# A change to a kernel

A Trainium2 kernel in Tile for eight cores. Each change is traced through the code before it is run; then its result is given, and at the end why.

## The inputs

From the reference program:

~~~python
D_MODEL = 1024
BATCH = 1
SEQ = 512
DEPTH = 1
GRID_W = 64
CTX_LEN = 256
NA_HEADS = 8
NA_HEAD_DIM = 64
NA_WIN_ROWS = 8
NA_WIN_COLS = 16
GDN_HEADS = 4
GDN_HEAD_DIM = 128
GDN_CONV = 5
GDN_CHUNK = 64
D_FF = 2816
N_MOD = 9
ROPE_THETA = 10000.0
LN_EPS = 1e-6
NORM_EPS = 1e-6
DEEPNORM_ALPHA = (2 * DEPTH) ** 0.25
DEEPNORM_BETA = (8 * DEPTH) ** -0.25
NA_W = NA_HEADS * NA_HEAD_DIM
GDN_W = GDN_HEADS * GDN_HEAD_DIM
IN_SIZES = (NA_W, NA_W, NA_W, 3 * GDN_W, GDN_W, 2 * GDN_HEADS, 2 * GDN_HEADS, D_MODEL, D_MODEL)
kernel_name = 'hybrid_natten_gdn_macaron_dit_layer'
_drawn_inputs = setup_float32
def setup_float32(seed: int = 0) -> dict:
    key = jax.random.key(0)
    ks = jax.random.split(key, 22)
    f32 = jnp.float32
    def nrm(k, shape, scale=1.0):
        return jax.random.normal(k, shape, f32) * scale
    n_in = sum(IN_SIZES)
    dt = jnp.exp(jax.random.uniform(ks[14], (DEPTH, 2, GDN_HEADS), f32, math.log(1e-3), math.log(1e-1)))
    return {
        'x': nrm(ks[0], (BATCH, SEQ, D_MODEL)),
        'c': nrm(ks[1], (BATCH, D_MODEL)),
        'ctx': nrm(ks[2], (BATCH, CTX_LEN, D_MODEL)),
        'c_ctx': nrm(ks[3], (D_MODEL,)),
        'w_ada': nrm(ks[4], (DEPTH, D_MODEL, N_MOD * D_MODEL), 0.5 * D_MODEL ** -0.5),
        'b_ada': nrm(ks[5], (DEPTH, N_MOD * D_MODEL), 0.02),
        'ln_g': 1.0 + nrm(ks[6], (DEPTH, 3, D_MODEL), 0.02),
        'ln_b': nrm(ks[7], (DEPTH, 3, D_MODEL), 0.02),
        'ffn1_w_in': nrm(ks[8], (DEPTH, D_MODEL, 2 * D_FF), D_MODEL ** -0.5),
        'ffn1_w_out': nrm(ks[9], (DEPTH, D_FF, D_MODEL), DEEPNORM_BETA * D_FF ** -0.5),
        'w_in': nrm(ks[10], (DEPTH, D_MODEL, n_in), D_MODEL ** -0.5),
        'na_rpb': nrm(ks[11], (DEPTH, NA_HEADS, 2 * NA_WIN_ROWS - 1, 2 * NA_WIN_COLS - 1), 0.1),
        'gdn_conv_w': nrm(ks[12], (DEPTH, GDN_CONV, 3 * GDN_W), GDN_CONV ** -0.5),
        'gdn_a_log': jnp.log(jax.random.uniform(ks[13], (DEPTH, 2, GDN_HEADS), f32, 1.0, 16.0)),
        'gdn_dt_bias': dt + jnp.log(-jnp.expm1(-dt)),
        'gdn_norm_w': 1.0 + nrm(ks[15], (DEPTH, GDN_HEAD_DIM), 0.02),
        'w_pa': nrm(ks[16], (DEPTH, NA_W, D_MODEL), NA_W ** -0.5),
        'w_pb': nrm(ks[17], (DEPTH, GDN_W, D_MODEL), GDN_W ** -0.5),
        'w_o': nrm(ks[18], (DEPTH, D_MODEL, D_MODEL), DEEPNORM_BETA * D_MODEL ** -0.5),
        'ffn2_w_in': nrm(ks[19], (DEPTH, D_MODEL, 2 * D_FF), D_MODEL ** -0.5),
        'ffn2_w_out': nrm(ks[20], (DEPTH, D_FF, D_MODEL), DEEPNORM_BETA * D_FF ** -0.5),
    }
def setup_float32(seed=0):
    import zlib
    import numpy as np
    out = dict(_drawn_inputs(seed))
    spreads = {}
    factors = {'ctx': 5.743,
     'c_ctx': 3.452,
     'b_ada': 7.221,
     'na_rpb': 8.0,
     'gdn_a_log': 5.941,
     'gdn_dt_bias': 3.325,
     'gdn_norm_w': 8.0}
    for name, (base, spread) in spreads.items():
        noise = np.random.default_rng([zlib.crc32(name.encode()), seed]).standard_normal(out[name].shape)
        drawn = base * np.exp(spread * noise) if base else spread * noise
        out[name] = __import__('jax').numpy.asarray(drawn.astype(out[name].dtype))
    for name, factor in factors.items():
        out[name] = (out[name] * factor).astype(out[name].dtype)
    return out
def setup_inputs():
    return {k: jnp.asarray(v).astype(jnp.bfloat16) for k, v in setup_float32(0).items()}
~~~

## The kernel

This version passes the check below. Parts that the changes do not touch are left out, as marked.

~~~python
import math
import numpy as np
import ml_dtypes
import concourse.bass as bass
from concourse import mybir
from concourse.libnrt import (
    PhysicalAddress,
    TRN2_NUM_CORES_PER_NODE as NODE,
    get_dma_mask_from_physical,
    logical_to_physical_core_id,
)
from contextlib import ExitStack
from concourse.kernels.custom_comms.operand import DstId, remote_transfer
BF = mybir.dt.bfloat16
F32 = mybir.dt.float32
A = mybir.AluOpType
AF = mybir.ActivationFunctionType
AX = mybir.AxisListType
GROUPS = [list(range(8))]
D = 1024
ALPHA = 2.0 ** 0.25
# ... lines 22 to 24 left out
def input_shard_spec():
    allc = ("core_a", "core_b", "hbm")
    quad = ("core_b", "hbm")
    return {
        "x": (None, "core_a", None),
        "ctx": (None, "core_a", None),
# ... lines 31 to 36 left out
def _consts():
# ... lines 38 to 45 left out
    before = [i[:, None] < i[None, :], i[:, None] > i[None, :]]
    m = np.zeros((2, 128, 2, 128), np.float32)
    linc = np.zeros((2, 128, 128), np.float32)
# ... lines 49 to 52 left out
        linc[d] = inc
# ... lines 54 to 67 left out
    mk = np.zeros((128, 3, 32), np.float32)
    kb = [0, 8, 24, 32]
    for q in range(4):
        for r in range(8):
            for x in range(16):
# ... lines 73 to 75 left out
                mk[r * 16 + x, (0, 1, 1, 2)[q]] = np.where((wk >= s) & (wk < s + 16), 0.0, NEG)
    parts = [("namask", mk), ("lvl", c.pop("lvl")), ("cossin", c.pop("cossin")), ("permT", c.pop("permT"))]
    c["pack"] = np.concatenate([p.astype(np.float32).reshape(128, -1) for _, p in parts], 1).astype(NPBF)
    del c["identf"]
    pmt = np.zeros((2, 128, 2, 128), np.float32)
    for q in range(2):
        r = np.arange(128)
        pmt[q, r, 0, (r + 64 * q) % 128] = 1.0
        own, other = 32 * q + np.arange(32), 32 - 32 * q + np.arange(32)
        pmt[q, other, 1, np.arange(32)] = 1.0
        pmt[q, 64 + np.arange(64), 1, 32 + np.arange(64)] = 1.0
        pmt[q, own, 1, 96 + np.arange(32)] = 1.0
# ... lines 88 to 93 left out
def kernel(tc, ins, outs, dbg=None):
    nc = tc.nc
    E = mybir.EngineType
    with tc.manual_schedule(engines={E.SP}):
        _body(tc, ins, outs, dbg)
def _body(tc, ins, outs, dbg):
    nc = tc.nc
    V, S, P, T, Y = nc.vector, nc.scalar, nc.gpsimd, nc.tensor, nc.sync
    ds = bass.ds
# ... lines 103 to 109 left out
    def behind(ins_, first):
        tc.add_manual_dep(ins_.ins, first.ins.name, NOSYNC, reason="activation table order")
        return ins_
    with ExitStack() as es:
        sb = es.enter_context(tc.sbuf_pool(name="sb", bufs=1))
        wp = es.enter_context(tc.sbuf_pool(name="wp", bufs=1))
        tp = es.enter_context(tc.sbuf_pool(name="tp", bufs=2))
        ps = es.enter_context(tc.psum_pool(name="ps", bufs=1))
        dr = es.enter_context(tc.tile_pool(name="dr", bufs=1, space=bass.MemoryType.DRAM))
        def tile(shape, dt, name, tag=None):
            return sb.tile(shape, dt, name=name, tag=tag or name)
        def tmp(shape, dt, name, bufs=2):
            return tp.tile(shape, dt, name=name, tag=name, bufs=bufs)
        def mm_ps(shape, dt=F32, name="mm"):
            return ps.tile(shape, dt, name=name, tag="mm", bufs=2)
        def acc_ps(shape, dt=F32, name="acc"):
            return ps.tile(shape, dt, name=name, tag="acc", bufs=3)
        def na_ps(shape, dt=F32, name="na"):
# ... lines 128 to 131 left out
        def yd(dst, src, after=None):
            d_ = Y.dma_start(out=dst, in_=src)
            if after is not None:
                tc.add_manual_dep(d_.ins, after.ins.name, SYNC, reason="keep the queue short before an exchange")
            return d_
        def warm(n, bank=None):
            w_ = (bank or na_ps)([128, 512], F32, "warm")
            for _ in range(n):
                T.matmul(w_[:].rearrange("p (a b) -> p a b", a=4), identb[:], identb[:].unsqueeze(1).to_broadcast([128, 4, 128]), start=True, stop=True)
        nstream = [0]
        def bcast_x(pairs, **kw):
            nstream[0] += 1
            with tc.collective(replica_groups=GROUPS, shared_outs=[d for d, _ in pairs], sems=1, stream=f"b{nstream[0]}") as cc:
# ... lines 145 to 147 left out
                cc.wait_inc(cc.sems[0], inc, acquire=[d for d, _ in pairs])
        def p2p(outs_, sends, own=False):
            nstream[0] += 1
            with tc.collective(replica_groups=GROUPS, shared_outs=outs_, sems=len(sends) + own, stream=f"p{nstream[0]}") as cc:
                cnts = []
                loc = dict(local_sem=cc.sems[len(sends)]) if own else {}
                srcs = {}
                for pi, mk in enumerate(sends):
                    cnt = set()
                    for arm in tc.SwitchCoreId([mybir.EngineType.Pool], n=4 * NODE):
# ... lines 158 to 160 left out
                        for rel, src, dst in mk(r):
                            pp = logical_to_physical_core_id((lg - r + (r ^ rel)) % NODE, arm.node_id_4 & 1, trn_type="TRN2")
                            pa = PhysicalAddress.from_phys(pp)
                            mask = get_dma_mask_from_physical(arm.pa.phys, pp)
                            n += bin(mask).count("1")
                            cc.remote_dma_fused(
                                [
                                    remote_transfer(
                                        dst_ids=[DstId(rid=arm.pa.rid, pnc=pa.pnc)],
# ... lines 170 to 178 left out
                        if own and pi == len(sends) - 1:
# ... lines 180 to 189 left out
        S.dma_start(out=cvec[:, 0:1], in_=ins["c"].rearrange("a p -> p a"))
        S.dma_start(out=cvec[:, 1:2], in_=ins["c_ctx"].rearrange("(p a) -> p a", a=1))
# ... lines 192 to 195 left out
        S.dma_start(out=badar[:], in_=ins["b_ada"][0].rearrange("(b p) -> b p", p=128))
        pid = Y.partition_id()
        par = pid % 2
        hh = pid // 2
        pq = hh % 2
        gidx = par * 4 + hh
        xt = [tile([128, D], BF, f"xt{i}") for i in range(3)]
        for i in range(2):
            yd(xt[i][:], ins["x"][0, ds(pq * 128 if i == 0 else 128 - pq * 128, 128), :])
        yd(wada[:, 0:2048], ins["w_ada"][0, :, 0:2048])
        for i in range(2):
            yd(xt[2][i * 64 : i * 64 + 64, :], ins["ctx"][0, ds(pq * 64 if i == 0 else 64 - pq * 64, 64), :])
        slots = tile([128, 2, 128], BF, "slots")
        yd(slots[:], K["slots"][ds(par, 1)].rearrange("o p a b -> p (o a) b"))
# ... lines 210 to 226 left out
        for i, v in enumerate((EPS, EPS / (ALPHA * ALPHA), -0.5 * math.log(128.0), 0.0, 128 * EPS * 4 * EPS)):
            V.memset(epsb[:, i : i + 1], v)
        FSEG = ((0, 0, 256), (768, 2816, 256), (256, 256, 448), (1024, 2816 + 256, 384), (704, 2816 + 640, 64))
        def ffn_in(name):
            w1 = wp.tile([128, 8, 1408], BF, name=name + "_w1", tag="w1")
            src = ins[name + "_w_in"][0].rearrange("(k p) n -> p k n", p=128)
            qd = (pid % 4) * 704
            def load(segs, after=None):
                for dst, o, n in segs:
                    yd(w1[:, :, dst : dst + n], src[:, :, ds(qd + o, n)], after)
                    after = None
            return w1, load
        def ffn_out(name, after=None):
            w2 = wp.tile([128, 6, D], BF, name=name + "_w2", tag="w2")
            src2 = ins[name + "_w_out"][0]
            yd(w2[:, 0:5, :], src2[0:640, :].rearrange("(k p) n -> p k n", p=128), after)
            yd(w2[64:128, 5, :], src2[640:704, :])
            m_ = P.memset(w2[0:64, 5, :], 0.0)
            if after is not None:
                tc.add_manual_dep(m_.ins, after.ins.name, SYNC, reason="keep the exchanges first on Pool")
            return w2
        def yload(name, shape, dt, src):
            t_ = tile(shape, dt, name)
            yd(t_[:], src)
            return t_
        def ln_rows(i, after=None):
            if i:
                t_ = tile([128, 2, 512], BF, f"lngb{i}", "lngb")
                for q, nm in enumerate(("ln_g", "ln_b")):
                    for h_ in range(2):
                        yd(t_[h_ * 64 : (h_ + 1) * 64, q, :], ins[nm][0, i, h_ * 512 : (h_ + 1) * 512].partition_broadcast(64), after)
                        after = None
                return t_
            t_ = tile([96, 2, D], BF, f"lngb{i}", "lngb")
            yd(t_[:, 0, :], ins["ln_g"][0, i].partition_broadcast(96), after)
            yd(t_[:, 1, :], ins["ln_b"][0, i].partition_broadcast(96))
            return t_
        w1a, load1 = ffn_in("ffn1")
        load1(FSEG[0:1])
        convr = yload("convr", [15, 128], BF, ins["gdn_conv_w"][0].rearrange("j (t n) -> (j t) n", t=3)[:, ds(hh * 128, 128)])
        rpbT = tile([63, 15], BF, "rpbT")
        P.memset(rpbT[:], 0.0)
        yd(rpbT[16:47, :], ins["na_rpb"][0].rearrange("h a b -> b h a")[:, ds(pid, 1), :].rearrange("b h a -> b (h a)"))
        def rsqrt_act(dst, src, eps_col, n, scale=1.0, fold=3):
            i_ = S.activation(dst, src, AF.Ln, bias=epsb[0:n, eps_col : eps_col + 1], scale=scale)
            if "lnexp" in st8:
                behind(i_, st8["lnexp"])
            S.activation(dst, dst, AF.Exp, scale=-0.5, bias=epsb[0:n, fold : fold + 1])
        ec = tile([128, 2], F32, "ec")
        V.tensor_scalar(out=ec[:], in0=cvec[:], scalar1=-80.0, scalar2=None, op0=A.max)
        S.activation(ec[:], ec[:], AF.Exp, scale=-1.0)
        lnmark = [None]
        st8 = {}
        def ln_stats(src_halves, n, eps_col, mid=None):
            st = tmp([128, 2, 6], F32, "st", bufs=3)
            for h_, s_ in enumerate(src_halves):
                V.bn_stats(out=st[0:n, h_, :], in_=s_)
                if mid and h_ == 0:
                    mid()
            mv = tmp([128, 2], F32, "mv", bufs=3)
            lnmark[0] = V.bn_aggr(out=mv[0:n, :], in_=st[0:n, :, :])
            rs = tmp([128, 1], F32, "rstd", bufs=3)
            rsqrt_act(rs[0:n, :], mv[0:n, 1:2], eps_col, n)
            return mv, rs
        modT = tile([128, 72, 2], F32, "modT")
        sts = [ln_stats([xt[0][:, 0:512], xt[0][:, 512:1024]], 128, 0)]
        V.tensor_scalar(out=ec[:], in0=ec[:], scalar1=1.0, scalar2=None, op0=A.add)
        V.reciprocal(ec[:], ec[:])
        sc = tile([128, 2], BF, "sc")
        V.tensor_tensor(out=sc[:], in0=ec[:], in1=cvec[:], op=A.mult)
        def norm0():
            nb = tmp([128, 1], F32, "nb")
            V.tensor_scalar(out=nb[:], in0=sts[0][0][:, 0:1], scalar1=sts[0][1][:, 0:1], scalar2=-1.0, op0=A.mult, op1=A.mult)
            S.activation(xn[0][:], xt[0][:], AF.Identity, scale=sts[0][1][:, 0:1], bias=nb[:, 0:1])
        xn = [tile([128, D], BF, f"xn{i}", ("x230", "x231", "x1")[i]) for i in range(3)]
        sts.append(ln_stats([xt[1][:, 0:512], xt[1][:, 512:1024]], 128, 0, norm0))
        bps = na_ps([128, 72], BF, "bps")
        T.transpose(bps[:], badar[:], identb[0:72, 0:72])
        badaT = tile([128, 72], F32, "badaT")
        def ada_mm(b0, b1, name):
            n = b1 - b0
            p_ = na_ps([128, n, 2], F32, "ada_ps")
            for b in range(b0, b1):
                T.matmul(p_[:, b - b0, :], wada[:, b * 128 : (b + 1) * 128], sc[:], start=True, stop=True)
            s_ = tile([128, n * 2], F32, name + "_s")
            mk_ = V.tensor_copy(s_[:], p_[:].rearrange("p a b -> p (a b)"))
            r_ = tile([128, 8, n * 2], F32, name + "_r", "yT" if n > 16 else None)
            bcast_x([(r_[:], s_[:])], repeat="R p f -> S p R f")
# ... lines 315 to 321 stand in the diff
        ytab = dr.tile([8, 63, 8], BF, name="ytab")
        rsrc = bass.AP(tensor=rpbT[:].tensor, offset=rpbT[:].offset + 7, ap=[list(rpbT[:].ap[0]), [-1, 8], [1, 8]])
        yd(ytab[:].rearrange("r p f -> p r f"), rsrc)
# ... lines 325 to 330 stand in the diff
        normw = yload("normw", [128, 1], BF, ins["gdn_norm_w"].rearrange("a p -> p a"))
        parity = yload("parity", [128, 1], F32, K["parity"][:, ds(par, 1)])
        linc = yload("linc", [128, 128], F32, K["linc"][ds(par, 1)].rearrange("o p b -> p (o b)"))
        dmask = yload("dmask", [128, 2, 128], BF, K["dmask"][ds(par, 1)].rearrange("o p a b -> p (o a) b"))
        pack = yload("pack", [128, 2144], BF, K["pack"][:])
        namask = pack[:, 0:96].rearrange("p (a b) -> p a b", a=3)
        lvl = pack[:, 96:992].rearrange("p (a b) -> p a b", a=7)
        cossin = pack[:, 992:2016].rearrange("p (a b) -> p a b", a=2)
        permT = pack[:, 2016:2144]
        bm = tile([128, 3, 256], BF, "bm")
        for q, sh in enumerate((0, -8, -16)):
            yd(bm[:, q, :], bass.AP(tensor=ytab[:].tensor, offset=(31 + sh) * 8, ap=[[504, 8], [-8, 16], [1, 256]]))
        gb_next = []
        winr = ins["w_in"][0].rearrange("(k p) n -> p k n", p=128)
# ... lines 345 to 351 stand in the diff
        def load_wg(g, h_, after):
            yd(wg[g][:, 4 * h_ : 4 * h_ + 4, :], winr[:, 4 * h_ : 4 * h_ + 4, 3600 + g * 1024 : 4624 + g * 1024], after)
        warm(6)
        V.tensor_copy(badaT[:], bps[:])
        sts.append(ln_stats([xt[2][:, 0:512], xt[2][:, 512:1024]], 128, 0))
# ... lines 357 to 366 stand in the diff
        for k in range(8):
            V.tensor_scalar(out=u0[:, k, 0:256], in0=xps[k][:, 0:256], scalar1=modT[:, 8 + k, 0:1], scalar2=modT[:, k, 0:1], op0=A.mult, op1=A.add)
            S.activation(u0[:, k, 256:384], xps[k][:, 256:384], AF.Identity, scale=modT[:, 8 + k, 1:2], bias=modT[:, k, 1:2])
        identf = tile([128, 128], F32, "identf")
        P.tensor_copy(identf[:], identb[:])
        def mask_bias(after):
            for q in range(3):
                i_ = P.tensor_tensor(
                    out=bm[:, q, :].rearrange("p (w i) -> p w i", i=8),
                    in0=bm[:, q, :].rearrange("p (w i) -> p w i", i=8),
                    in1=namask[:, q, :].unsqueeze(2).to_broadcast([128, 32, 8]),
                    op=A.add,
                )
                tc.add_manual_dep(i_.ins, after.ins.name, SYNC, reason="keep the exchanges first on Pool")
        PCS = ((0, 3), (3, 6), (6, 8))
        PCS2 = ((0, 4), (4, 6), (6, 8))
        def ffn(uk, w1, w2, n, gate_blk, name, sends, mid=None, own=None, pre=None):
            N = 4 * n
            hT = tile([128, 6, N], BF, name + "_hT", tag="hT")
            S.preload_act_table_set(SILU)
            P.memset(hT[0:64, 5, :], 0.0)
            t0_ = 0
            ko = (0, 4, 1, 5, 2, 6, 3, 7) if own else range(8)
            if own:
                t0_ = n
                po = [acc_ps([128, 6, n], F32, "po") for _ in range(2)]
                for g_, o in ((0, 0), (1, 768)):
                    for m in range(6 - g_):
                        c0 = o + m * 128 if m < 5 else 640
                        for k in ko:
                            T.matmul(po[g_][:, m, :], w1[:, k, c0 : c0 + 128], own(k), start=k == 0, stop=k == 7)
                slo = tile([128, 6, n], BF, "slo", "qA")
                S.activation(slo[:, 0:5, :], po[0][:, 0:5, :], AF.Silu)
                S.activation(slo[64:128, 5, :], po[0][0:64, 5, :], AF.Silu)
                V.tensor_tensor(out=hT[64:128, 5, 0:n], in0=slo[64:128, 5, :], in1=po[0][64:128, 5, :], op=A.mult)
# ... lines 402 to 411 stand in the diff
                    S.activation(sl[:], pa[:], AF.Silu)
                    V.tensor_tensor(out=hT[:, m, t0_:N], in0=sl[:], in1=pb[:], op=A.mult)
                else:
                    for k in ko:
                        T.matmul(pa[:], w1[:, k, 640:768], uk(k), start=k == 0, stop=k == 7)
                    sl = tmp([128, R], BF, "ffn_sl")
                    S.activation(sl[64:128, :], pa[0:64, :], AF.Silu)
                    V.tensor_tensor(out=hT[64:128, m, t0_:N], in0=sl[64:128, :], in1=pa[64:128, :], op=A.mult)
                if mid:
                    mid(m)
            S.preload_act_table_set(LNEXP)
            yT = tile([128, 4, 8, n], BF, name + "_yT", tag="yT")
            pyo = []
            r0, r1 = (n, N) if own else (64, 352)
            mine = [(0, 64)] if own else [(0, 64), (352, 384)]
            def own_down(a):
                pyo.append((mm_ps if pre and a else acc_ps)([128, 4, n], F32, "pyo"))
                for k in range(6):
                    for j in range(4):
                        m = (4 * a + j) // 2 + 4 * (j % 2) if own else 4 * a + j
                        o = 0
                        for c0, c1 in mine:
                            T.matmul(
                                pyo[a][:, j, o : o + c1 - c0], w2[:, k, m * 128 : (m + 1) * 128], hT[:, k, c0:c1],
                                start=k == 0 and j == 0 and o == 0, stop=k == 5, skip_group_check=True,
                            )
                            o += c1 - c0
            def own_gate(a):
                if own:
                    for h_ in range(2):
                        m0 = gate_blk + 4 * h_ + 2 * a
                        g_ = modT[:, m0 : m0 + 2, 0:1].to_broadcast([128, 2, n])
                        V.tensor_tensor(out=yT[:, 0, 4 * a + h_ : 4 * a + 4 : 2, :], in0=pyo[a][:, h_::2, :], in1=g_, op=A.mult)
                else:
                    for t0, t1, e in ((0, 64, 0), (64, 96, 1)):
                        g_ = modT[:, gate_blk + 4 * a : gate_blk + 4 * a + 4, e : e + 1].to_broadcast([128, 4, t1 - t0])
                        V.tensor_tensor(out=yT[:, 0, 4 * a : 4 * a + 4, t0:t1], in0=pyo[a][:, :, t0:t1], in1=g_, op=A.mult)
            if pre:
                pre()
            own_down(0)
            for j in range(8):
                m = j if n > 64 else j // 2 + 4 * (j % 2)
                py = (mm_ps if j % 2 else na_ps)([128, r1 - r0], F32, "py")
                for k in range(6):
                    T.matmul(py[:], w2[:, k, m * 128 : (m + 1) * 128], hT[:, k, r0:r1], start=k == 0, stop=k == 5)
                for c0, c1, t0, t1, e in ((0, 192, 0, 64, 0), (192, 288, 64, 96, 1)) if not own else ((0, R, 0, n, 0),):
                    src = py[:, c0:c1].rearrange("p (s t) -> p s t", t=t1 - t0)
                    s0 = 1
                    g_ = modT[:, gate_blk + m, e : e + 1]
                    if j % 2:
                        V.tensor_scalar(out=yT[:, s0:, j, t0:t1], in0=src, scalar1=g_, scalar2=None, op0=A.mult)
                    else:
# ... lines 464 to 469 stand in the diff
            own_down(1)
            own_gate(1)
            return yT, rT
        def residual_start(xres_, n):
            hold["z"] = z = [acc_ps([96, 512], F32, "z") for _ in range(2)]
            for h_ in range(2):
                T.matmul(z[h_][0:n, :], identb[0:n, 0:n], xres_[0:n, h_ * 512 : (h_ + 1) * 512], start=True, stop=False, skip_group_check=True)
        def residual(n, parts):
            pcs = PCS if len(parts) > 1 else ((0, 8),)
            z = hold["z"]
            todo = [(p_, k) for p_ in parts[:1] for k in range(8)] + [(p_, k) for a, b in pcs for p_ in parts[1:] for k in range(a, b)]
            if parts[1:]:
                todo = todo[:4] + todo[8:26] + todo[4:8] + todo[26:]
            last = {}
            for i_, (p_, k) in enumerate(todo):
                last[k // 4] = i_
            for i_, (p_, k) in enumerate(todo):
                mk_ = T.matmul(
                    z[k // 4][0:n, (k % 4) * 128 : (k % 4 + 1) * 128],
                    p_(k),
                    identb[:],
                    start=False,
                    stop=last[k // 4] == i_,
                    skip_group_check=True,
                )
                if i_ == 17:
                    hold["zm"] = mk_
            return [z[0][0:n, :], z[1][0:n, :]]
        def post_ln(z, n, dst, done=None, first=None):
            mv, rs = ln_stats(z, n, 1)
            if first:
                first(mv)
            gb = gb_next.pop()
            zn = tile([96, D], BF, "zn", "sha")
            nb = tmp([128, 1], F32, "nb")
            h0, h1 = slice(0, 512), slice(512, 1024)
            V.scalar_tensor_tensor(out=zn[0:n, h0], in0=z[0], scalar=mv[0:n, 0:1], in1=gb[0:n, 0, h0], op0=A.subtract, op1=A.mult)
            V.tensor_scalar(out=nb[0:n, :], in0=mv[0:n, 0:1], scalar1=rs[0:n, 0:1], scalar2=-1.0, op0=A.mult, op1=A.mult)
            S.activation(zn[0:n, h1], z[1], AF.Identity, scale=rs[0:n, 0:1], bias=nb[0:n, 0:1])
            V.scalar_tensor_tensor(out=dst[0:n, h0], in0=zn[0:n, h0], scalar=rs[0:n, 0:1], in1=gb[0:n, 1, h0], op0=A.mult, op1=A.add)
            if done:
                done(0)
            V.tensor_tensor(out=zn[0:n, h1], in0=zn[0:n, h1], in1=gb[0:n, 0, h1], op=A.mult)
            V.tensor_tensor(out=dst[0:n, h1], in0=zn[0:n, h1], in1=gb[0:n, 1, h1], op=A.add)
            if done:
                done(1)
        def mod_T(xsrc, n, blk, uT_out):
            halves = [xsrc[0:n, 0:512], xsrc[0:n, 512:1024]]
            mv, rs = ln_stats(halves, n, 0)
            xm = tile([96, D], BF, "xm", "shb")
            for h_ in range(2):
                hs = slice(h_ * 512, h_ * 512 + 512)
                V.tensor_scalar(out=xm[0:n, hs], in0=halves[h_], scalar1=mv[0:n, 0:1], scalar2=rs[0:n, 0:1], op0=A.subtract, op1=A.mult)
            for h_ in range(2):
                warm(2)
                pss = [(na_ps if h_ else mm_ps)([128, 2, n], BF, f"t_ps{q}") for q in "vs"]
                for k in range(4):
                    T.transpose(pss[k % 2][:, k // 2, :], xm[0:n, (4 * h_ + k) * 128 : (4 * h_ + k + 1) * 128], identb[0:n, 0:n])
                for k in range(4):
                    kk = 4 * h_ + k
# ... lines 530 to 536 stand in the diff
        def residual2(xs_, parts):
            nz = 2 if parts[1:] else 1
            w = 512 // nz
            z = []
            todo = [(p_, c) for p_ in parts[:1] for c in range(4)] + [(p_, c) for a, b in PCS2 for p_ in parts[1:] for c in range(a // 2, b // 2)]
            if parts[1:]:
                todo = todo[:2] + todo[4:10] + todo[10:13] + todo[2:4] + todo[13:]
            last = {c * 128 // w: i_ for i_, (p_, c) in enumerate(todo)}
            for i_, (p_, c) in enumerate(todo):
                q = c * 128 // w
                if q == len(z):
                    z.append(acc_ps([128, w], F32, "z"))
                    for j_, (l_, r_) in enumerate(xs_):
                        T.matmul(z[q][:], l_, r_[:, q * w : (q + 1) * w], start=j_ == 0, stop=False, skip_group_check=True)
                o = c * 128 - q * w
                T.matmul(z[q][:, o : o + 128], p_(c), identb[:], start=False, stop=i_ == last[q], skip_group_check=True)
            return z
        def ln_stats2(srcs, eps_col):
            st = tmp([128, 2, 6], F32, "st", bufs=3)
            for i_, src in enumerate(srcs):
                V.bn_stats(out=st[:, i_, :], in_=src)
            mv = tmp([128, 2], F32, "mv", bufs=3)
            lnmark[0] = V.bn_aggr(out=mv[:], in_=st[:, 0 : len(srcs), :])
            pm = acc_ps([128, 3], F32, "pm")
            T.matmul(pm[:, 0:1], st8["dif"][:], mv[:, 0:1], start=True, stop=True)
            T.matmul(pm[:, 1:3], st8["avgf"][:], mv[:], start=True, stop=True)
            m2 = tmp([128, 3], F32, "m2")
            V.tensor_tensor(out=m2[:], in0=pm[:], in1=st8["epsr"][:, eps_col, :], op=A.add)
            rs = tmp([128, 1], F32, "rstd", bufs=3)
            i_ = S.activation(rs[:], m2[:, 0:1], AF.Ln, scale=m2[:, 0:1], bias=m2[:, 2:3])
            S.activation(rs[:], rs[:], AF.Exp, scale=-0.5, bias=epsb[:, 3:4])
            return m2, rs
        def post_ln2(z, dst, done=None):
            m2, rs = ln_stats2([z_[:] for z_ in z], 1)
            gb = gb_next.pop()
            zn = tile([128, 512], BF, "zn", "sha")
            for i_, z_ in enumerate(z):
                cs_ = slice(i_ * 512 // len(z), (i_ + 1) * 512 // len(z))
                V.scalar_tensor_tensor(out=zn[:, cs_], in0=z_[:], scalar=m2[:, 1:2], in1=gb[:, 0, cs_], op0=A.subtract, op1=A.mult)
            n = 1 if done is None else 2
            for q in range(n):
                cs_ = slice(q * 512 // n, (q + 1) * 512 // n)
                V.scalar_tensor_tensor(out=dst[:, cs_], in0=zn[:, cs_], scalar=rs[:, 0:1], in1=gb[:, 1, cs_], op0=A.mult, op1=A.add)
                if done:
                    done(q)
        def mod_T2(xsrc, blk, uT_out):
            m2, rs = ln_stats2([xsrc[:]], 0)
            xm = tile([128, 512], BF, "xm", "shb")
            V.tensor_scalar(out=xm[:], in0=xsrc[:], scalar1=m2[:, 1:2], scalar2=rs[:, 0:1], op0=A.subtract, op1=A.mult)
            warm(6)
            pss = [mm_ps([128, 2, 128], BF, "t_psv"), na_ps([128, 2, 128], BF, "t_pss")]
            for c in range(4):
                T.transpose(pss[c % 2][:, c // 2, :], xm[:, c * 128 : (c + 1) * 128], identb[:])
            for c in range(4):
                for h_ in range(2):
                    k = c + 4 * h_
                    t_ps = pss[c % 2][:, c // 2, h_ * 64 : (h_ + 1) * 64]
                    s_, b_ = modT[:, blk + 8 + k, 0:1], modT[:, blk + k, 0:1]
                    if c % 2 == 0 or c == 3 and h_ == 0:
                        V.tensor_scalar(out=uT_out[:, 2 * c + h_, :], in0=t_ps, scalar1=s_, scalar2=b_, op0=A.mult, op1=A.add)
                    else:
                        S.activation(uT_out[:, 2 * c + h_, :], t_ps, AF.Identity, scale=s_, bias=b_)
        def sends1(yT, rT, a, b):
            slot = lambda r, d: 1 if d == 1 else 2 + ((r ^ d) & 1)
            return lambda r: [(d, yT[:, slot(r, d), a:b, :], rT[:, d - 1, a:b, :]) for d in (1, 2, 3)]
        def sends2(yT, rT, a, b):
            return lambda r: [(d, yT[:, d, a:b, :], rT[:, d - 1, a:b, :]) for d in (1, 2, 3)]
        nea = tile([128, 1], F32, "nea")
        wabp = tile([128, 8, 16], BF, "wabp")
        hold = {}
        diag = tile([128, 15, 128], BF, "diag")
        def mid1(m):
            if m == 0:
                cps = acc_ps([128, 15], BF, "cps")
                T.transpose(cps[:], convr[:], identb[0:15, 0:15])
                convc = tile([128, 15], F32, "convc")
                V.tensor_copy(convc[:], cps[:])
                for q in range(15):
# ... lines 615 to 630 stand in the diff
        S.activation(nea[:], alog[:, 0:1], AF.Exp)
        V.tensor_scalar(out=nea[:], in0=nea[:], scalar1=-1.0, scalar2=None, op0=A.mult)
        for f in range(2):
            V.tensor_copy(
                wabp[:, :, f * 8 : f * 8 + 8].rearrange("p k (h d) -> p k h d", h=4),
                wab[:, :, f * 8 : f * 8 + 8].rearrange("p k (d h) -> p k h d", d=2),
            )
        z = residual(96, [lambda k: yT[:, 0, k, :]] + [(lambda k, d=d: rT[:, d, k, :]) for d in range(3)])
        warm(24)
        x1 = tile([96, D], BF, "x1")
        load_wg(0, 0, hold["zm"])
        load_wg(0, 1, None)
        load_wg(1, 0, None)
        post_ln(z, 96, x1)
        dump("x1", x1[:])
        u2 = tile([128, 2, 8, 96], BF, "u2", "u")
        mod_T(x1, 96, 24, u2[:, 0])
        p2p([u2[:, 1, q : q + 4, :] for q in (0, 4)], [lambda r, q=q: [(1, u2[:, 0, q : q + 4, :], u2[:, 1, q : q + 4, :])] for q in (0, 4)], True)
        dump("u2", u2[:])
        warm(3)
        abp = na_ps([16, 96], F32, "abp")
        for k in range(8):
            T.matmul(abp[:], wabp[:, k, :], u2[:, 0, k, :], start=k == 0, stop=k == 7)
        abs_ = tile([16, 2, 96], BF, "abs")
        V.tensor_copy(abs_[:, 0, :], abp[:])
        V.tensor_tensor(out=abs_[:, 1, :], in0=abp[:], in1=abs_[:, 0, :], op=A.subtract)
        abl = tile([2, 2, 512], BF, "abl")
        abc = tile([2, 2, 256], BF, "abc")
        bcast_x(
            [(d_[:].rearrange("p e (r t) -> p e r t", r=8), abs_[:, :, t0:t1]) for d_, t0, t1 in ((abl, 0, 64), (abc, 64, 96))],
            rearrange="R (f S) e t -> S f e R t",
        )
        sg = tile([128, 2, 8, 64], BF, "sg")
        def gate(g):
            gp = na_ps([128, 8, 64], F32, "gp")
            for m in range(8):
                for k in range(8):
                    mk_ = T.matmul(gp[:, m, :], wg[g][:, k, m * 128 : (m + 1) * 128], u2[:, 0, k, 0:64], start=k == 0, stop=k == 7)
                if m == 5:
                    load_wg(1, 1, mk_)
            return lambda: S.activation(sg[:, g], gp[:], AF.Tanh, scale=0.5)
        gate0 = gate(0)
        recv = {}
        snda = wp.tile([128, 3, 8, 192], BF, name="snda", tag="w2")
        def pj(t, j, eng, bank=mm_ps):
            pp = bank([128, 192], F32, "pp")
            for k in range(8):
                T.matmul(
                    pp[:].rearrange("p (a b) -> p a b", a=2), wq[:, k, t * 512 + j * 128 : t * 512 + (j + 1) * 128], u2[:, :, k, :], start=k == 0, stop=k == 7
                )
            src = pp[:].unsqueeze(1).to_broadcast([128, 2, 192])
            dst = snda[:, t, 2 * j : 2 * j + 2, :]
            return V.tensor_copy(dst, src) if eng == 0 else S.activation(dst, src, AF.Copy)
        def a2a(t):
            rcv = tile([128, 8, 192], BF, f"rcv{t}", ("yT", "hT", "rT")[t])
            bcast_x([(rcv[:], snda[:, t])], rearrange="R p S f -> S p R f")
            recv[t] = rcv
        for j in range(4):
            pj(1, j, j % 2)
        a2a(1)
        gps = na_ps([128, 6, 2], F32, "gps")
# ... lines 692 to 696 left out
        V.tensor_scalar(out=sx[:, 0, :], in0=gps[:, :, 0], scalar1=alog[:, 1:2], scalar2=None, op0=A.add)
        V.tensor_scalar(out=sx[:, 1, :], in0=gps[:, :, 1], scalar1=-1.0, scalar2=None, op0=A.mult)
        sabs = tile([128, 2, 6], F32, "sabs")
        V.tensor_scalar(out=sabs[:], in0=sx[:], scalar1=-1.0, scalar2=None, op0=A.mult)
        wq_mark = V.tensor_tensor(out=sabs[:], in0=sabs[:], in1=sx[:], op=A.min)
        load_wq(2, wq_mark)
# ... lines 703 to 710 left out
        V.tensor_scalar(out=ser[:], in0=sabs[:], scalar1=-0.25, scalar2=1.0 / 3.0, op0=A.mult, op1=A.add)
        V.tensor_tensor(out=ser[:], in0=ser[:], in1=sabs[:], op=A.mult)
# ... lines 713 to 715 left out
        V.tensor_scalar(out=small[:], in0=sabs[:], scalar1=2.0 ** -6, scalar2=None, op0=A.is_lt)
        V.copy_predicated(w1p[:], small[:], ser[:])
        sp = tile([128, 2, 6], F32, "sp")
        V.scalar_tensor_tensor(out=sp[:], in0=sx[:], scalar=0.0, in1=w1p[:], op0=A.max, op1=A.add)
        gg = tile([128, 6], F32, "gg")
        V.tensor_scalar(out=gg[:], in0=sp[:, 0, :], scalar1=nea[:, 0:1], scalar2=None, op0=A.mult)
        pj(0, 1, 1)
        pj(0, 2, 1, acc_ps)
        flat4 = lambda t_: t_.rearrange("p a b -> p (a b)")
        cs = lambda c: slice(c * 128, (c + 1) * 128)
        def conv(t, res):
# ... lines 727 to 746 left out
            for lo, n, src in parts:
                cp = na_ps([128, 512], F32, "cp")
# ... lines 749 to 762 left out
        def rope(s_, name, res, eng=None):
            h_ = tile([128, 512], BF, name)
            res["h"] = h_
            pr_ = na_ps([128, 512], F32, "pr_")
# ... lines 767 to 774 left out
        def run_all(g_):
            for _ in g_:
# ... lines 777 to 785 left out
        def decay(lo, hi, col):
            n = hi - lo
            rb = acc_ps([128, 4, 128], F32, "rb")
# ... lines 789 to 798 left out
        Gps = na_ps([128, 2, 6], F32, "Gps")
# ... lines 800 to 805 left out
        V.tensor_tensor(out=R1[:], in0=G[:, 0, :], in1=sp[:, 1, :], op=A.subtract)
        nG = tile([128, 6], F32, "nG")
        V.tensor_scalar(out=nG[:], in0=G[:, 0, :], scalar1=-1.0, scalar2=None, op0=A.mult)
        ev = tile([128, 4, 6], F32, "ev")
        V.tensor_tensor(out=ev[:, 0, :], in0=G[:, 1, :], in1=G[:, 0, :], op=A.subtract)
        V.tensor_copy(ev[:, 1, :], G[:, 1, :])
        V.tensor_copy(ev[:, 2, :], R1[:])
        V.tensor_scalar(out=ev[:, 3, :], in0=sp[:, 1, :], scalar1=-1.0, scalar2=-math.log(2.0), op0=A.mult, op1=A.add)
# ... lines 814 to 829 left out
        for _ in gk:
# ... lines 831 to 834 left out
        V.tensor_scalar(out=ebw, in0=ebw, scalar1=-1.0, scalar2=None, op0=A.mult)
        kTl = rr_["h"]
        ssk = acc_ps([128, 6], F32, "ssk")
# ... lines 838 to 840 left out
        kk = {}
        for lo, hi in ((4, 6), (0, 4)):
            kk[lo] = na_ps([128, 4, 128], F32, "kk")
            for c in range(lo, hi):
                T.matmul(kk[lo][:, c - lo, :], kch(c), kch(c), start=True, stop=True)
        for _ in gr:
# ... lines 847 to 850 left out
        V.tensor_scalar(out=ssc[:], in0=ssk[:], scalar1=4 * EPS, scalar2=None, op0=A.add)
# ... lines 852 to 854 left out
        V.tensor_scalar(out=rk2n[:], in0=rk2[:], scalar1=-1.0, scalar2=None, op0=A.mult)
# ... lines 856 to 866 left out
        for lo, hi in ((4, 6), (0, 4)):
            for c in range(lo, hi):
                V.scalar_tensor_tensor(out=NT[:, c, :], in0=kk[lo][:, c - lo, :], scalar=rk2n[:, c : c + 1], in1=E1[:, c, :], op0=A.mult, op1=A.mult)
                if c % 2:
                    V.tensor_tensor(out=N0[:, c - 1 : c + 1, :], in0=NT[:, c - 1 : c + 1, :], in1=lvl[:, 0:1, :].to_broadcast([128, 2, 128]), op=A.mult)
        V.tensor_tensor(out=etail, in0=rk2[:], in1=etail, op=A.mult)
# ... lines 873 to 882 left out
        def na_prep():
# ... lines 884 to 886 left out
            kv = tile([128, 2, 64, 8], BF, "kvA", "xres")
# ... lines 888 to 899 left out
            na["pe"] = tile([128, 4, 512], BF, "pe", "yT")
# ... lines 901 to 903 left out
        def na_vn(g0):
            idx = list(range(g0, min(g0 + 4, len(starts) + 2)))
            vp = na_ps([128, 4, 128], BF, "vp")
# ... lines 907 to 917 left out
        def na_stage(q, st_):
            pe, pts = na["pe"][:, q, :], na["pts"][:, q % 2]
            if st_ == 0:
                sc_ = na_ps([128, 512], F32, "sc_")
# ... lines 922 to 926 left out
                V.reduce_max(out=mx[:], in_=sc_[:], axis=AX.X)
# ... lines 928 to 934 left out
            elif st_ == 1:
                V.reciprocal(nst[q][:], nst[q][:])
                V.tensor_scalar(out=pe, in0=pe, scalar1=nst[q][:, 0:1], scalar2=None, op0=A.mult)
            elif st_ == 2:
                pt = na_ps([128, 4, 128], BF, "pt")
# ... lines 940 to 942 left out
            else:
                op2 = na_ps([128, 128], F32, "op2")
# ... lines 945 to 958 left out
        def moved(t_, f, l):
            b = 1 << l
            v = t_[:, f].rearrange("p c (k two b) -> p (c k) two b", two=2, b=b)
            return v[:, :, ds(apars[f], 1), :]
        def xp_step(l, g):
            xp = mm_ps([128, 2, 128], F32, "xp")
# ... lines 965 to 978 left out
        def tp_first(g):
            Tp = acc_ps([128, 2, 2, 128], F32, "Tp")
# ... lines 981 to 1004 left out
        def load_merge(after):
# ... lines 1006 to 1008 left out
            yd(st8["wz"], winr[:, :, 3072:3584], after)
            for i_, nm in enumerate(("w_pa", "w_pb")):
                yd(st8["wpab"][:, i_], ins[nm][0].rearrange("(k p) n -> p k n", p=128))
            wo_ = wp.tile([128, 8, D], BF, name="wo", tag="wg0")
            st8["wo"] = wo_
            yd(wo_[:], ins["w_o"][0].rearrange("(k p) n -> p k n", p=128))
# ... lines 1015 to 1018 left out
        def gate_g(g):
            gp = acc_ps([128, 8, 64], F32, "gp")
# ... lines 1021 to 1027 left out
        def gate_z():
            zp = acc_ps([128, 4, 64], F32, "zp")
# ... lines 1030 to 1040 left out
        V.tensor_scalar(out=ry[:].bitcast(I32), in0=ssc[:].bitcast(I32), scalar1=1, scalar2=None, op0=A.logical_shift_right)
        V.tensor_scalar(out=ry[:].bitcast(I32), in0=ry[:].bitcast(I32), scalar1=-1.0, scalar2=float(0x5F3759DF), op0=A.mult, op1=A.add)
        for _ in range(3):
# ... lines 1044 to 1049 left out
        def kn_mm():
            st8["kn"] = kn = na_ps([128, 6, 128], BF, "kn")
# ... lines 1052 to 1057 left out
        def vn_mm():
            st8["vn"] = vn = na_ps([128, 6, 128], BF, "vn")
# ... lines 1060 to 1063 left out
        def filler_q():
# ... lines 1065 to 1069 left out
            rbC = na_ps([128, 4, 128], F32, "rbC")
# ... lines 1071 to 1078 left out
            qk = na_ps([128, 4, 128], F32, "qk")
# ... lines 1080 to 1090 left out
            ssq = na_ps([1, 512], F32, "ssq")
# ... lines 1092 to 1096 left out
            bcast_x([(ssq_r[:], ssq_s[:].rearrange("p (s t) -> p s t", s=8))], rearrange="R p S f -> S p R f")
# ... lines 1098 to 1132 left out
        spA = acc_ps([128, 4, 128], F32, "spA")
        spB = acc_ps([128, 128], F32, "spB")
# ... lines 1135 to 1137 left out
        def up_mm(g):
            up = mm_ps([128, 2, 256], F32, "up")
# ... lines 1140 to 1142 left out
        def ap_mm(lo, hi):
            ap_ = mm_ps([128, 4, 128], F32, "ap_")
# ... lines 1145 to 1148 left out
        def scan_src(s_):
            cr = cregs[order[s_]]
            T.matmul(slot_(s_), flat(kt)[:, ds(cr * 128, 128)], flat(uw)[:, ds(cr * 256, 128)], start=s_ in (0, 4), stop=True, skip_group_check=True)
        def scan_step(s_):
            dst = Sb[:] if s_ == 0 else S_all[:, s_ - 1, :]
            if s_ > 0:
                prev = Sb[:] if s_ == 1 else S_all[:, s_ - 2, :]
                T.matmul(slot_(s_), flat(AT)[:, ds(cregs[order[s_]] * 128, 128)], prev, start=False, stop=True, skip_group_check=True)
            V.tensor_copy(dst, slot_(s_))
        def na_rest():
            yield
            for q, st_ in ((2, 0), (0, 1), (2, 4), (1, 1), (0, 2), (3, 0), (2, 1), (0, 5), (3, 4)):
                if st_ == 0:
                    na_sc(q)
                elif st_ == 4:
                    na_exp(q)
                elif st_ == 5:
# ... lines 1166 to 1172 left out
        def fillx(n, lanes=1):
            for _ in range(n):
# ... lines 1175 to 1214 left out
        with tc.high_priority():
            wps = mm_ps([128, 512], F32, "wps")
            for c in range(4):
                T.matmul(wps[:, cs(c)], uw[:, c, 128:256], aT[:, c, :], start=True, stop=True)
            op_ = mm_ps([128, 512], F32, "op_")
# ... lines 1220 to 1224 left out
        with tc.high_priority():
            for c in range(4):
                T.matmul(op_[:, cs(c)], flat(S_all[:])[:, ds(cregs["l", c] * 128, 128)], Qp[:, cs(c)], start=False, stop=True, skip_group_check=True)
# ... lines 1228 to 1230 left out
        bcast_x([(ob_r[:], ob_s[:].rearrange("p (s t) -> p s t", s=8))], rearrange="R p S f -> S p R f")
# ... lines 1232 to 1241 left out
        V.tensor_tensor(out=ob[:], in0=ob_r[:, 0::2, :], in1=ob_r[:, 1::2, :], op=A.add)
# ... lines 1243 to 1246 left out
        warm(2, acc_ps)
        obq = tile([128, 4, 64], BF, "obq")
        V.tensor_tensor(out=obq[:], in0=ob[:], in1=ob[:], op=A.mult)
        na_do(3, 2)
        na_do(2, 3)
        warm(1, acc_ps)
        oss = mm_ps([128, 256], F32, "oss")
        T.matmul(oss[:], onesb[:], obq[:].rearrange("p a b -> p (a b)"), start=True, stop=False)
        T.matmul(oss[:].rearrange("p (a b) -> p a b", a=4), qeps[:], st8["ssq"][:, 0::2, :], start=False, stop=True)
        V.scalar_tensor_tensor(out=zs[:], in0=zs[:], scalar=1.0, in1=st8["zp"][:], op0=A.add, op1=A.mult)
# ... lines 1257 to 1259 left out
        bcast_x([(oa_r[:], na["oa_s"][:])], rearrange="R p S f -> S p R f")
        V.tensor_scalar(out=zs[:], in0=zs[:], scalar1=normw[:, 0:1], scalar2=0.5, op0=A.mult, op1=A.mult)
        orr = tile([128, 256], F32, "orr", "sh1")
        rsqrt_act(orr[:], oss[:], 4, 128, scale=1.0 / 128.0)
        V.tensor_tensor(out=ob[:], in0=ob[:], in1=zs[:], op=A.mult)
        obg = tile([128, 4, 64], BF, "obg")
        V.tensor_tensor(out=obg[:].rearrange("p a b -> p (a b)"), in0=ob[:].rearrange("p a b -> p (a b)"), in1=orr[:], op=A.mult)
        warm(5, acc_ps)
        ybp = mm_ps([128, 8, 64], F32, "ybp")
# ... lines 1269 to 1286 left out
        V.tensor_tensor(out=oa[:], in0=oa_r[:, 0::2, :], in1=oa_r[:, 1::2, :], op=A.add)
        yb = tile([128, 8, 64], BF, "yb", "sha")
        V.tensor_tensor(out=yb[:], in0=ybp[:], in1=sg[:, 1], op=A.mult)
        ym = tile([128, 8, 64], BF, "ym", "qA")
        for h_ in range(2):
            hm = slice(4 * h_, 4 * h_ + 4)
            yap = mm_ps([128, 4, 64], F32, "yap")
# ... lines 1294 to 1302 left out
        y2p = [acc_ps([128, 4, 64], F32, "y2p") for _ in range(2)]
# ... lines 1304 to 1311 left out
        for h_ in range(2):
            V.tensor_tensor(out=y2[:, :, h_, :], in0=y2p[h_][:], in1=modT[:, 40 + 4 * h_ : 44 + 4 * h_, 0:1].to_broadcast([128, 4, 64]), op=A.mult)
# ... lines 1314 to 1330 left out
        tc.add_manual_dep(pm_.ins, lnmark[0].ins.name, SYNC, reason="keep the exchanges first on Pool")
        w2b = st8["w2b"]
        yT2, rT2 = ffn(lambda k: u3[:, 1:4, 2 * (k % 4) + k // 4, :], w1b, w2b, 64, 64, "f2", sends2, own=lambda k: u3[:, 0, 2 * (k % 4) + k // 4, :])
# ... lines 1334 to 1340 left out
        with tc.collective(replica_groups=GROUPS, shared_outs=[frs[:]], sems=3, stream=f"g{nstream[0]}") as cc:
            def done(q):
                fr_ = frs[:, q]
                for arm in tc.SwitchCoreId([mybir.EngineType.Pool], n=4 * NODE):
# ... lines 1345 to 1347 left out
                    pa = PhysicalAddress.from_phys(pp)
                    if r:
                        mask = get_dma_mask_from_physical(arm.pa.phys, pp)
                        cc.remote_dma_fused(
                            [
                                remote_transfer(
                                    dst_ids=[DstId(rid=arm.pa.rid, pnc=pa.pnc)],
# ... lines 1355 to 1364 left out
                    else:
                        n = 0
                        for j in range(1, 8):
                            pq_ = logical_to_physical_core_id((lg + j) % NODE, arm.node_id_4 & 1, trn_type="TRN2")
                            n += bin(get_dma_mask_from_physical(pq_, arm.pa.phys)).count("1")
# ... lines 1370 to 1380 left out
~~~

## The check

Each version is built for the chip and then run in the instruction-level simulator with its race detector on. The run must end, and the outputs must be finite and agree with the reference within bounds. A version can fail by a data race, a semaphore race, a deadlock, NaN or inf, wrong values, a read of memory that it has not written, or a refusal by the build. The simulator fills memory that was never written with NaN and refuses most reads of bytes that still belong to an earlier tile. Tile gives a tile its slot at its first write; tiles of one tag take their slots in the order in which the code first writes them, while other ready work may be reordered; a deadlock over slots is found when the kernel is built. The race detector takes semaphore waits and drains, with what follows from them, as order. Queue order serves between TensorE's matmuls and transposes, except in the row-tile case below; on another engine it does not order a compute instruction's write after an earlier compute instruction's read, whatever the distance. It also counts as data races, when nothing orders them, two engines on one PSUM bank and 32-partition quadrant, reads included; two matmuls from different row tiles of one tiling mode into one bank and quadrant; and two Pool instructions in which different Q7 cores both read or both write the same 16 partitions, the cores being counted from each operand's start partition. A wait on an engine's compute instruction covers its earlier compute instructions. Most reads of SBUF or PSUM bytes last written under another tensor's name are refused, padding included.

## Change 1, to the kernel above

~~~diff
--- before.py
+++ after.py
@@ -315,7 +315,7 @@
             return r_, mk_
         def ada_fin(b0, b1, r_, badaT):
             m_ = modT[:, b0:b1, :]
-            V.reduce_sum(out=m_.rearrange("p a b -> p (a b)"), in_=r_[:].rearrange("p r f -> p f r"), axis=AX.X)
+            V.reduce_sum(out=m_.rearrange("p a b -> p (a b)"), in_=r_.rearrange("p r f -> p f r"), axis=AX.X)
             V.tensor_tensor(out=m_, in0=m_, in1=badaT[:, b0:b1].unsqueeze(2).to_broadcast([128, b1 - b0, 2]), op=A.add)
         r0_, a0_mark = ada_mm(0, 16, "ada0")
         load1(FSEG[1:5], a0_mark)
@@ -325,6 +325,9 @@
         yd(wada[:, 2048:5632], ins["w_ada"][0, :, 2048:5632])
         yd(wada[:, 5632:9216], ins["w_ada"][0, :, 5632:9216])
         w2a = ffn_out("ffn1")
+        xres = tile([96, D], BF, "xres")
+        yd(xres[0:64, :], ins["x"][0, ds((pid % 4) * 64, 64), :])
+        yd(xres[64:96, :], ins["ctx"][0, ds((pid % 4) * 32, 32), :])
         alog = tile([128, 2], BF, "alog")
         yd(alog[:, 0:1], ins["gdn_a_log"][0].rearrange("a b -> (a b)")[ds(gidx, 1)].partition_broadcast(128))
         yd(alog[:, 1:2], ins["gdn_dt_bias"][0].rearrange("a b -> (a b)")[ds(gidx, 1)].partition_broadcast(128))
@@ -345,7 +348,6 @@
         wq = wp.tile([128, 8, 1536], BF, name="wq", tag="wq")
         wab = wp.tile([128, 8, 16], BF, name="wab", tag="wab")
         yd(wab[:], winr[:, :, 3584:3600])
-        xres = tile([96, D], BF, "xres")
         def load_wq(t, after):
             yd(wq[:, :, t * 512 : (t + 1) * 512], winr[:, :, ds(1536 - par * 1536 + t * 512, 512)], after)
         wg = [wp.tile([128, 8, D], BF, name=f"wg{g}", tag=f"wg{g}") for g in range(2)]
@@ -357,10 +359,10 @@
         for j in (1, 2):
             mv, rs = sts[j]
             V.tensor_scalar(out=xn[j][:], in0=xt[j][:], scalar1=mv[:, 0:1], scalar2=rs[:, 0:1], op0=A.subtract, op1=A.mult)
-        ada_fin(0, 16, r0_, badaT)
+        ada_fin(0, 16, r0_[:], badaT)
         V.tensor_scalar(out=modT[:, 8:16, :], in0=modT[:, 8:16, :], scalar1=1.0, scalar2=None, op0=A.add)
         u0 = tile([128, 8, 384], BF, "u0", "u")
-        xps = [(mm_ps if k < 2 else acc_ps if k < 5 else na_ps)([128, 384], BF, "xt_ps") for k in range(8)]
+        xps = [(mm_ps if k < 2 else na_ps if k < 5 else acc_ps)([128, 384], BF, "xt_ps") for k in range(8)]
         for i in range(3):
             for k in range(8):
                 T.transpose(xps[k][:, i * 128 : (i + 1) * 128], xn[i][:, k * 128 : (k + 1) * 128], (slots[:, 0, :], identb[:], slots[:, 1, :])[i])
@@ -402,10 +404,19 @@
                 V.tensor_tensor(out=hT[:, 0:5, 0:n], in0=slo[:, 0:5, :], in1=po[1][:, 0:5, :], op=A.mult)
             R = N - t0_
             for m in range(6):
-                pa = mm_ps([128, R], F32, "pa")
+                if own or m > 1:
+                    pa = mm_ps([128, R], F32, "pa")
+                elif m == 0:
+                    pas = [mm_ps([128, R], F32, "pa") for _ in range(2)]
+                    for k in ko:
+                        for q in range(2):
+                            T.matmul(pas[q][:], w1[:, k, q * 128 : (q + 1) * 128], uk(k), start=k == 0, stop=k == 7)
                 if m < 5:
                     pb = na_ps([128, R], F32, "pb")
-                    for p_, o in ((pa, 0), (pb, 768)):
+                    if not own and m < 2:
+                        pa = pas[m]
+                    todo = ((pa, 0), (pb, 768)) if own or m > 1 else ((pb, 768),)
+                    for p_, o in todo:
                         for k in ko:
                             T.matmul(p_[:], w1[:, k, o + m * 128 : o + (m + 1) * 128], uk(k), start=k == 0, stop=k == 7)
                     sl = tmp([128, R], BF, "ffn_sl")
@@ -464,6 +475,8 @@
                         S.activation(yT[:, s0:, j, t0:t1], src, AF.Copy, scale=g_)
                 if j == 0:
                     own_gate(0)
+                if mid and j in (0, 2):
+                    mid(6 + j // 2)
             rT = tile([128, 3, 8, n], BF, name + "_rT", tag="rT")
             pcs = PCS if n > 64 else PCS2
             p2p([rT[:, :, a:b, :] for a, b in pcs], [sends(yT, rT, a, b) for a, b in pcs], True)
@@ -530,7 +543,7 @@
                     t_ps = pss[k % 2][:, k // 2, :]
                     for t0, t1, e in ((0, 64, 0), (64, 96, 1))[: 2 if n > 64 else 1]:
                         s_, b_ = modT[:, blk + 8 + kk, e : e + 1], modT[:, blk + kk, e : e + 1]
-                        if k % 2 == 0 or k % 4 == 3 and e:
+                        if k % 2 == 0 or kk == 7 and e:
                             V.tensor_scalar(out=uT_out[:, kk, t0:t1], in0=t_ps[:, t0:t1], scalar1=s_, scalar2=b_, op0=A.mult, op1=A.add)
                         else:
                             S.activation(uT_out[:, kk, t0:t1], t_ps[:, t0:t1], AF.Identity, scale=s_, bias=b_)
@@ -615,16 +628,18 @@
                     P.tensor_scalar(out=diag[:, q, :], in0=identb[:], scalar1=convc[:, q : q + 1], scalar2=None, op0=A.mult)
             if m == 2:
                 hold["r1"], hold["mk"] = ada_mm(16, 72, "ada1")
-                yd(xres[0:64, :], ins["x"][0, ds((pid % 4) * 64, 64), :], hold["mk"])
-                yd(xres[64:96, :], ins["ctx"][0, ds((pid % 4) * 32, 32), :])
-                load_wq(1, None)
+                load_wq(1, hold["mk"])
                 load_wq(0, None)
                 gb_next.append(ln_rows(0))
             if m == 4:
-                ada_fin(16, 72, hold["r1"], badaT)
+                ada_fin(16, 24, hold["r1"][:, :, 0:16], badaT)
+                V.tensor_scalar(out=modT[:, 16:24, :], in0=modT[:, 16:24, :], scalar1=0.5 / ALPHA, scalar2=None, op0=A.mult)
+            if m == 6:
+                ada_fin(24, 72, hold["r1"][:, :, 16:112], badaT)
+            if m == 7:
                 for b0 in (32, 56):
                     hold["fin"] = V.tensor_scalar(out=modT[:, b0 : b0 + 8, :], in0=modT[:, b0 : b0 + 8, :], scalar1=1.0, scalar2=None, op0=A.add)
-                for b0, f in ((16, 0.5 / ALPHA), (40, 1.0 / ALPHA), (64, 0.5 / ALPHA)):
+                for b0, f in ((40, 1.0 / ALPHA), (64, 0.5 / ALPHA)):
                     V.tensor_scalar(out=modT[:, b0 : b0 + 8, :], in0=modT[:, b0 : b0 + 8, :], scalar1=f, scalar2=None, op0=A.mult)
         yT, rT = ffn(lambda k: u0[:, k, :], w1a, w2a, 96, 16, "f1", sends1, mid1, pre=lambda: residual_start(xres, 96))
         mask_bias(hold["fin"])
~~~

### Trace

1. The hunks, in order.
 - `ada_fin` calls `r_.rearrange` instead of `r_[:].rearrange`, so it now takes an access pattern.
 - `xres` (tag "xres", [96, 1024] BF) and its two loads move up, just behind `ffn_out("ffn1")`; the old declaration goes.
 - `ada_fin(0, 16, r0_[:], badaT)` follows the new form. In `xps`, tags "na" and "acc" swap: k 2–4 take na, k 5–7 take acc.
 - `ffn`: without `own`, m 0 and 1 get their `pa` as two "mm" tiles, filled in one interleaved loop.
 - `ffn`: `mid(6)` runs after j 0 and `mid(7)` after j 2 of the down projection.
 - `mod_T`: one Vector/Scalar choice changes from `k % 4 == 3 and e` to `kk == 7 and e`.
 - `mid1`: xres loads go, `load_wq(1)` takes `hold["mk"]`, and the finish of modT is split over m 4, 6 and 7.

2. `ada_fin` shapes. `ada_mm(16, 72)` has n = 56, so `r_` is [128, 8, 112]. The slice `[:, :, 0:16]` holds blocks 16–23 at two columns each, against output `modT[:, 16:24, :]`, 16 values. The slice 16:112 holds 96 columns, against 24:72, 48 × 2 = 96. The first call passes 8 × 32 for 16 blocks. Every caller now passes an AP, and the reduce is fp32 in SBUF. These agree.

3. Values of modT. Blocks 16–23 are reduced, biased and multiplied by 0.5/ALPHA at m 4. Blocks 24–71 are reduced at m 6; at m 7 blocks 32–39 and 56–63 get +1, 40–47 the factor 1/ALPHA, 64–71 the factor 0.5/ALPHA. Each block is scaled once, as before. Is a block read before its finish in program order? ffn1 has `gate_blk` 16, so `own_gate(0)` reads 16–19 and the `py` gates read 16–23, all after m 4. `hold["fin"]` is set at m 7, and `mask_bias(hold["fin"])` comes after `ffn`. Closed.

4. `xres`. Rows 0–63 come from x and 64–95 from ctx, so `xres_[0:n, ...]` with n = 96 finds every row written under that name. Its first write is now earlier, but the only other printed tile of that tag is `kvA`, much later. Does the SP queue, kept in written order, gain a wait that could stall it? The two loads have no `after` and a fresh slot, so no. The removed `hold["mk"]` wait sat on the first xres DMA; it now sits on `load_wq(1, hold["mk"])`, the next DMA in that block, and `load_wq(0, None)` still follows it on SP.

5. `xps` banks. Each tile is [128, 384] BF, 768 bytes, one bank. The i-outer loop keeps all eight alive: mm 2, na 3, acc 3. The definition of `na_ps` is partly left out, but the earlier form also had three na tiles alive (k 5–7), and 2 + 3 + 3 fills eight banks. Earlier na users `bps`, `ada_ps` and `warm` are read or finished before: `V.tensor_copy(badaT[:], bps[:])` stands after `warm(6)`, and `mk_` copies `ada_ps`. The evacuation reads each `xps[k]` on both Vector and Scalar; a pair on one bank is serialised, and that pairing is the same for any tag. Closed.

6. Interleaved `pa`. At m 0 two mm tiles are first written, after `xps[0]` and `xps[1]` have been evacuated. Each is 384 × 4 = 1536 bytes and has its own 2 KiB bank. The Trainium skill's PSUM page says `first_mm` clears bits over the bank holding the output and only that bank, so the two open groups do not disturb each other. Columns are q*128 to q*128 + 128, thus 0–255, which `FSEG[0]` loaded.
 - m 0: `pa = pas[0]`, todo is only `(pb, 768)`.
 - m 1: the outer `if` takes no branch, then `pa = pas[1]`, and again only pb runs.
 - m 2: a new mm tile needs the slot of `pas[0]`, which the `sl` activation of m 0 has read; m 3 needs that of `pas[1]`, read at m 1.
 - m 5: `m > 1`, so `pa` is fresh for the `else` branch.
Between `pas` and their readers, `mid1(0)` takes an acc tile only. With `own`, all m take the old path. `ko` is a range and can be walked again. Closed.

7. Tag "yT". `ada_mm` names its result's tag `"yT" if n > 16 else None`, so `hold["r1"]` sits in slot "yT" of pool `sb`, which has bufs=1. `ffn` writes its own `yT`, tag "yT", first at j 0 by `S.activation(yT[:, s0:, j, ...])`, and then in `own_gate(0)`. Now `mid(6)`, after those in the text, reads r1 again: `ada_fin(24, 72, hold["r1"][:, :, 16:112], badaT)`. Is that a cycle over the slot? The first write of `yT` must wait for the release of r1, and the release depends on all readers of r1, the late one included.

8. What does the late reduce wait on? It reads r1, filled by the broadcast of m 2, and writes `modT[:, 24:72, :]`. It reads nothing of `yT`. The j 0 gate reads block 16 and `own_gate(0)` reads blocks 16–19; in bytes per partition that is 128–159, while the reduce writes 192–575. The ranges are disjoint, so no write-after-read edge joins them by overlap. The add after it reads the same blocks and `badaT`, written long before. Vector is not in `manual_schedule(engines={E.SP})`, so ready Vector work may go ahead of the blocked `own_gate(0)`. The reduce is then issued, r1 is released, and `yT` gets the slot. No TensorE or Pool step needed for the broadcast stands behind `yT`: the sends of m 2 precede it on every core, and the `p2p` sends come later. The order r1 then `yT` is that of their first writes. The cycle does not close under byte-range dependences; it would if the tracker treated all of modT as one unit. Nothing printed shows such coarse tracking.

9. Could the late read find `yT` data instead? The release waits for all accessors of r1, so the first `yT` write is ordered after the reduce by a semaphore. The remote writes into r1 are complete before it, by `cc.wait_inc(..., acquire=...)`. No race and no stale read.

10. `mid(7)` at j 2 is Vector work on modT, needing only `mid(6)`. In ffn2 the call passes no `mid`, so `if mid and j in (0, 2)` is skipped. `mid1` has no branch that 6 or 7 would repeat.

11. `mod_T`. For k = 3, h_ 0, e = 1 the piece t 64–96 goes from Vector to Scalar with the same `s_`, `b_`: `AF.Identity` with scale and bias pointers in fp32 SBUF. Values are alike. The odd tile is then shared by two engines only at kk = 7, where same-bank accesses are serialised.

12. Weighing. Shapes, scaling, banks and queue order hold. The riskiest new access is the late read of r1 after `yT`'s first write in the text; it closes because the reduce into `modT[:, 24:72, :]` needs nothing that waits for `yT` and Vector may take it first. What remains is a slot deadlock at build should the scheduler not lift it. The forecast is a pass.

Verdict before the run: it passes the check (chance of passing: 70 in 100).

### Result

The version deadlocked.

~~~text
concourse.bass_interp.DeadlockException: Deadlock detected!
Tile avgf_8617 (needed by I-8618, InstTensorTensor from kernel.py::1288) is waiting for a slot of tag 'linc' of pool 'sb' (bufs=1); all of that tag's slots are held by linc_236.
Tile f1_yT_539 (needed by I-602, InstTensorTensor from kernel.py::459) is waiting for a slot of tag 'yT' of pool 'sb' (bufs=1); all of that tag's slots are held by ada1_r_470.
Tile py_646 (needed by I-647, InstMatmult from kernel.py::467) is waiting for a slot of tag 'mm' of pool 'ps' (bufs=2); all of that tag's slots are held by py_606, py_628.
If the tiles on a line above must be live at the same time, raise bufs= for their tag or give some of them another tag.
Core 0, ins I-601, InstActivation from kernel.py::475 deadlocked waiting for instruction I-600, InstActivation from kernel.py::475 to start in instruction I-601
Core 0, ins I-603, InstTensorTensor from kernel.py::459 deadlocked waiting for instruction I-602, InstTensorTensor from kernel.py::459 to start in instruction I-603
Core 0, ins I-604, InstTensorReduce from kernel.py::318 deadlocked waiting for instruction I-603, InstTensorTensor from kernel.py::459 to start in instruction I-604
Core 0, ins I-605, InstTensorTensor from kernel.py::319 deadlocked waiting for instruction I-604, InstTensorReduce from kernel.py::318 to complete in instruction I-605
Core 0, ins I-613, InstTensorScalarPtr from kernel.py::473 deadlocked waiting for instruction I-605, InstTensorTensor from kernel.py::319 to start in instruction I-613
Core 0, ins I-614, InstTensorScalarPtr from kernel.py::473 deadlocked waiting for instruction I-613, InstTensorScalarPtr from kernel.py::473 to start in instruction I-614
Core 0, ins I-622, InstActivation from kernel.py::475 deadlocked waiting for instruction I-601, InstActivation from kernel.py::475 to start in instruction I-622
[cut]
~~~

## Trying a fix

Steps 7 and 12 named this cycle: f1_yT_539, needed by I-602, wants the slot of ada1_r_470; its reader I-604 waits for I-603, behind I-602. Step 8's reordering did not happen. r1 needs a slot first rewritten after mid(6): "rT" fits, 3584 bytes within ffn1's 4608.

~~~diff
--- before.py
+++ after.py
@@ -311,5 +311,5 @@
             s_ = tile([128, n * 2], F32, name + "_s")
             mk_ = V.tensor_copy(s_[:], p_[:].rearrange("p a b -> p (a b)"))
-            r_ = tile([128, 8, n * 2], F32, name + "_r", "yT" if n > 16 else None)
+            r_ = tile([128, 8, n * 2], F32, name + "_r", "rT" if n > 16 else None)
             bcast_x([(r_[:], s_[:])], repeat="R p f -> S p R f")
             return r_, mk_
~~~

The gates can write yT at once, so the reduce behind them runs and frees r1. The printed rT is first written by the later p2p, whose sends follow mid(6) and mid(7), so no cycle returns and the tag does not grow. The risks are a left-out user of the tag, remote writes reusing bytes of an earlier broadcast, and a fault in the PSUM changes that the deadlock hid. None is visible in the printed lines. Chance of passing: 87 in 100.

The patched version passed the check.

The run confirms that the late finish of modT works once r1 sits under tag "rT"; it tests no other hunk alone and was not made on a chip. The patch cures the fault and keeps every part of change 1. It gives up the independence of r1 and `rT`: `p2p` may fill `rT` only after the reduce of `mid(6)`. The reuse of broadcast bytes by remote writes, listed as a risk before the run, is thus in the printed lines; what they do not show is a fault in it. Calling `mid(6)` before the first yT write would be another place, at the cost of that placement.

## Why change 1 failed

With one slot in `sb`, the next tile of a tag can be written only after the last read of the tile before it. That comes from Tile's releases, which depend on all accessors. If that last read keeps a place on Vector behind a write of the next tile, the wait is a ring. The message shows that the place was kept; why the edge exists it does not name, and same-engine order is likely.

Before change 1, all of `r_` was read at m 4, ahead of any yT write.

On a chip. The build stops while the instructions are being ordered, so no program exists and nothing reaches a chip.

The trace in hindsight. Step 7 asked the right question and step 8 closed it wrongly. It wrote that "ready Vector work may go ahead of the blocked `own_gate(0)`", taking this from the absence of a data edge and from Vector not being named in `manual_schedule(engines={E.SP})`. The permission to reorder other ready work was taken to hold for Vector here; the message shows that it did not.

The arithmetic was right: the modT ranges 128–159 and 192–575 do not meet. It did not bear on the edge that held. The printed order alone showed the danger: tag "yT", bufs=1, the new owner's writes at j 0, then a read of the old owner on the same engine as `own_gate(0)`. Step 12 named this very deadlock as what remained and still forecast a pass. Step 9 rests on the same assumption, since it orders the yT write after a reduce that was never given a place in the order.

To carry over. When a read of a bufs=1 tile is moved later, compare its place in the text with the writes of the next tile of that tag. If it follows any of them on the same engine, or needs work that does, do not count on the scheduler lifting it ahead.
